# A change to a kernel

A Trainium2 kernel in raw Bass. Each change is traced through the code before it is run; then its result is given, and at the end why.

## The inputs

From the reference program:

~~~python
D_MODEL = 1024
BATCH = 1
SEQ = 256
DEPTH = 1
DEC_BATCH = 8
DEC_SEQ = 8
PAST_LEN = 2048
PAGE_SIZE = 128
HG_W = D_MODEL // 2
HG_DK = 128
HG_DV = 128
HG_H = HG_W // HG_DK
HG_CHUNK = 64
RW_W = D_MODEL - HG_W
RW_N = 64
RW_H = RW_W // RW_N
RW_DECAY_LORA = 64
RW_A_LORA = 64
RW_G_LORA = 128
HG_COLS = 2 * HG_H * HG_DK + 2 * HG_H * HG_DV
RW_COLS = 3 * RW_W + RW_DECAY_LORA + RW_A_LORA + RW_G_LORA
MIX_W = HG_H * HG_DV + RW_W
N_EXPERTS = 32
TOP_K = 4
D_FF = D_MODEL
SWIGLU_LIMIT = 7.0
SWIGLU_ALPHA = 1.702
MOE_BLOCK = 128
NORM_EPS = 1e-6
RW_GN_EPS = 64e-5
kernel_name = "hymba_style_hgrn2_rwkv7_moe_step"
F32 = jnp.float32
_drawn_inputs = setup_inputs
def setup_inputs(seed: int = 0) -> dict:
    key = jax.random.key(seed)
    keys = jax.random.split(key, 32)
    ks = iter([keys[j] for j in range(32)])
    def nrm(shape, s):
        return jax.random.normal(next(ks), shape, F32) * s
    L = DEPTH
    return {
        "x_prompt": nrm((BATCH, SEQ, D_MODEL), 1.0),
        "x_sample": nrm((DEC_BATCH, DEC_SEQ, D_MODEL), 1.0),
        "state_hgrn": nrm((L, DEC_BATCH, HG_H, HG_DK, HG_DV), 0.5),
        "state_rwkv": nrm((L, DEC_BATCH, RW_H, RW_N, RW_N), 0.2),
        "state_shift": nrm((L, DEC_BATCH, D_MODEL), 1.0),
        "norm_mix": 1.0 + nrm((L, D_MODEL), 0.05),
        "w_in": nrm((L, D_MODEL, HG_COLS + RW_COLS), D_MODEL ** -0.5),
        "lb_logits": nrm((L + 1, HG_H * HG_DK), 1.0),
        "hg_norm_w": 1.0 + nrm((L, HG_DV), 0.05),
        "rw_mu": jax.random.uniform(next(ks), (L, RW_COLS), F32, 0.0, 1.0),
        "rw_w0": nrm((L, RW_W), 0.5),
        "rw_w2": nrm((L, RW_DECAY_LORA, RW_W), 0.1),
        "rw_a0": nrm((L, RW_W), 0.1),
        "rw_a2": nrm((L, RW_A_LORA, RW_W), 0.1),
        "rw_g2": nrm((L, RW_G_LORA, RW_W), RW_G_LORA ** -0.5),
        "rw_k_k": 0.85 + nrm((L, RW_W), 0.05),
        "rw_k_a": 1.0 + nrm((L, RW_W), 0.05),
        "rw_r_k": nrm((L, RW_H, RW_N), 0.1),
        "rw_lnx_w": 1.0 + nrm((L, RW_W), 0.05),
        "rw_lnx_b": nrm((L, RW_W), 0.01),
        "w_out": nrm((L, MIX_W, D_MODEL), MIX_W ** -0.5),
        "norm_ffn": 1.0 + nrm((L, D_MODEL), 0.05),
        "w_router": nrm((L, D_MODEL, N_EXPERTS), D_MODEL ** -0.5),
        "b_router": nrm((L, N_EXPERTS), 0.01),
        "w_gate_up": nrm((L, N_EXPERTS, D_MODEL, 2 * D_FF), D_MODEL ** -0.5),
        "b_gate_up": nrm((L, N_EXPERTS, 2 * D_FF), 0.01),
        "w_down": nrm((L, N_EXPERTS, D_FF, D_MODEL), D_FF ** -0.5),
        "b_down": nrm((L, N_EXPERTS, D_MODEL), 0.01),
        "norm_final": 1.0 + nrm((D_MODEL,), 0.05),
    }
def setup_inputs(seed=0):
    import zlib
    import numpy as np
    out = dict(_drawn_inputs(seed))
    spreads = {}
    factors = {'rw_k_k': 3.363, 'b_gate_up': 8.0, 'b_down': 8.0}
    for name, (base, spread) in spreads.items():
        noise = np.random.default_rng([zlib.crc32(name.encode()), seed]).standard_normal(out[name].shape)
        drawn = base * np.exp(spread * noise) if base else spread * noise
        out[name] = __import__('jax').numpy.asarray(drawn.astype(out[name].dtype))
    for name, factor in factors.items():
        out[name] = (out[name] * factor).astype(out[name].dtype)
    return out
~~~

## The kernel

This version passes the check below. Parts that the changes do not touch are left out, as marked.

~~~python
import math
from contextlib import ExitStack
import concourse.bass as bass
from concourse import mybir
P = 128
F32 = mybir.dt.float32
F32R = mybir.dt.float32r
I32 = mybir.dt.int32
U32 = mybir.dt.uint32
ALU = mybir.AluOpType
ACT = mybir.ActivationFunctionType
AX = mybir.AxisListType
DM = 1024
KT = DM // P
NP_, NS, TS = 256, 8, 8
NT = NP_ + NS * TS
NTP = NT + NS
TOFF, TN = [0, 128, 256], [128, 128, 64]
HGH, RWH, RN = 4, 8, 64
WIN = 3840
WORDER = [(1, 0), (1, 1), (0, 0), (0, 1), (2, 0), (2, 1), (5, 0), (5, 1), (7, 0), (4, 0), (4, 1), (6, 0), (6, 1), (3, 0), (3, 1)]
NSLOT = 3
# ... lines 23 to 25 left out
RING = 24576
# ... lines 27 to 38 left out
LIMIT, ALPHA = 7.0, 1.702
LEVELS = [1, 2, 4, 8, 16, 32, 64]
# ... lines 41 to 48 stand in the diff
def proj_tiles():
    out = []
    for n, (g, u) in enumerate(WORDER):
# ... lines 52 to 55 left out
def psum_units():
    u, turn, ends = [], [0], []
    def add(stage, n=1, at=None, ended=True):
        k = sum(1 for s, _, _ in u if s == stage)
        for i in range(n):
            if at is None:
                u.append((stage, k + i, turn[0] % 8))
                turn[0] += 1
            else:
                u.append((stage, k + i, at[i]))
            if ended:
# ... lines 67 to 82 stand in the diff
            add("proj")
        if h < 64:
# ... lines 85 to 114 left out
    turn[0] = 7
# ... lines 116 to 217 left out
EW = 8
# ... lines 219 to 234 left out
    before, had = [], {}
# ... lines 236 to 240 left out
def build(nc, A, O):
    ctx = ExitStack()
    with ctx:
# ... lines 244 to 246 left out
        def S(name):
            if name not in sems:
                sems[name] = ctx.enter_context(nc.semaphore(name))
            return sems[name]
        def later(name, n, dt):
            return ctx.enter_context(nc.sbuf_tensor(name, [P, n], dt, side="right"))
        with nc.sbuf_tensor("hTb", [P, KT * NTP], F32, side="right") as hTb, \
                nc.sbuf_tensor("lor", [P, 6 * P], F32, side="right") as lorb:
# ... lines 255 to 260 left out
        ring = later("ring", RING, F32)
        def at(o, n):
            return ring[:, o:o + n]
        def slot(i):
            return at(2048 * (i % NSLOT), 2048).rearrange("p (c n) -> p c n", c=KT)
        W5 = HGH * NT
        mix = sb("mix", [P, 13 * W5])
        def marr(i):
            return mix[:, i * W5:(i + 1) * W5].rearrange("p (j t) -> p j t", t=NT)
        hq, hf, hk, hi, hg = (marr(i) for i in range(5))
        rr, rk, rv, rg, rs, ra, rkk, rbon = (marr(i) for i in range(5, 13))
# ... lines 272 to 275 left out
        hT = hTb[:, :].rearrange("p (c t) -> p c t", t=NTP)
        idg, idg2 = sb("idg", [P, P + 2 * NE]), sb("idg2", [64, 64 + NE])
        ident, ident64 = idg[:, NE:NE + P], idg2[:, NE:NE + 64]
# ... lines 279 to 282 left out
        ones = sb("ones", [P, P])
# ... lines 284 to 289 left out
        reset = rbon[:, 0, :]
# ... lines 291 to 302 stand in the diff
        w2a2 = sb("w2a2", [P, NE * 16])
        bgu = w2a2
        g2w = sb("g2w", [P, 512])
        st = sb("st", [P, 16])
# ... lines 307 to 311 left out
        def pcol(name, i=0):
            a, _ = PR[name]
            return par[:, a + i:a + i + 1]
        banks = [ctx.enter_context(nc.psum_tensor(f"bank{i}", [P, 512], F32)) for i in range(8)]
        def U(stage, k):
            return DONE[stage, k - 1]
        def bank(stage, i):
            return banks[BANK[UPOS[stage, i]]]
        ITOK, CBASE = 12288, 16384
# ... lines 321 to 324 left out
        hs = at(ITOK + 2560, 512).rearrange("p (h v) -> p h v", v=P)
        imask = at(ITOK + 3072, 1024).rearrange("p (b v) -> p b v", v=P)
        hs0 = at(8192, 4096).rearrange("p (b h v) -> p b h v", b=NS, h=HGH)
# ... lines 328 to 393 left out
        flag = sb("flag", [P, 2])
        flagi = sb("flagi", [1, 1], I32)
# ... lines 396 to 404 left out
        brows = hx[64:P, 2 * DM:3 * DM]
# ... lines 406 to 411 left out
        bdr = hx[64:64 + NE, 2 * DM:3 * DM]
# ... lines 413 to 427 left out
        def bc(ap, n):
# ... lines 429 to 437 left out
        def _(sync):
            def load(dst, src, name):
                sync.dma_start(dst, src).then_inc(S(name), 16)
            def params(name, src):
                a, k = PR[name]
                load(prow[a:a + k, :], src, "prow_in")
            xp, xs = A["x_prompt"], A["x_sample"]
            load(h[:, 0, :], xp[0, 0:P, :], "x0_wo0_in")
# ... lines 446 to 456 stand in the diff
                if n == 4:
                    sync.wait_ge(S("start_ready"), 5)
# ... lines 459 to 465 stand in the diff
                    load(w2a2[0:64, :], A["rw_w2"][0], "lora_in")
                    load(w2a2[64:128, :], A["rw_a2"][0], "lora_in")
                    load(g2w[:, :], A["rw_g2"][0], "lora_in")
                    load(hs0, A["state_hgrn"][0].rearrange("b h k v -> k b h v"), "hs0_in")
                if n == 4:
                    srw = A["state_rwkv"][0].rearrange("(b c) h v k -> c v b h k", c=2)
# ... lines 472 to 474 left out
                    load(wr[:, :, :], A["w_router"][0].rearrange("(c p) n -> p c n", p=P), "router_in")
                    load(brow[:, :], A["b_router"].broadcast_to([P, NE]), "router_in")
                    for x, r in enumerate((2, 4)):
                        load(nf2[x][:, :].rearrange("p (j r) -> p j r", r=r),
                             A["norm_ffn"][0].rearrange("(j p r) -> p j r", p=P, r=r), "router_in")
            w_out = A["w_out"][0].rearrange("(c p) n -> p c n", p=P)
# ... lines 481 to 487 stand in the diff
            load(h[:, 0, :], xp[0, 0:P, :], "x_in")
            load(h[:, 1, :], xp[0, P:2 * P, :], "x_in")
            wgu2 = A["w_gate_up"][0].rearrange("e (j p r) n -> p e j (r n)", j=4, r=2)
            wgu4 = A["w_gate_up"][0].rearrange("e (j p r) n -> p e j (r n)", j=2, r=4)
            wdn = A["w_down"][0].rearrange("e (p q) n -> p e (q n)", q=8)
# ... lines 493 to 497 left out
            def load_piece(k):
# ... lines 499 to 504 left out
                if k == NWS:
                    for x in range(2):
                        sync.wait_ge(S("unit_filled"), len(UNITS) + 1 + x)
# ... lines 508 to 513 left out
                if k >= len(PIECES) - 2:
                    load(wslot[k % NWS][:, 0:PIECE // 2], rows_in(kind, e, j)[:, 0:PIECE // 2], f"w{k % NWS}_in")
                    load(wslot[k % NWS][:, PIECE // 2:PIECE], rows_in(kind, e, j)[:, PIECE // 2:PIECE], ("mid_in", "end_in")[j])
                else:
                    load(wslot[k % NWS], rows_in(kind, e, j), f"w{k % NWS}_in")
# ... lines 519 to 535 stand in the diff
                        sync.wait_ge(S("w_used"), k)
                        with sync.Fori(0, NBLK - 1) as n:
                            with sync.Fori(0, NE) as x:
                                sync.wait_ge(S("over_step"), over(n * NE + x, 0))
                                for j in range(NGU):
                                    load(wslot[j], wgu4[:, x, j // 2, PIECE * (j % 2):PIECE * (j % 2) + PIECE], "over_in")
# ... lines 542 to 554 left out
            for tile in range(2):
                sync.wait_ge(S("y_done"), tile + 2)
                sync.dma_start(O[0][0, P * tile:P * tile + P, :], yrow[tile]).then_inc(S("y_out"), 16)
            sync.wait_ge(S("y_out"), 64)
        @block.gpsimd
        def _(pool):
            n = [0]
            def link(ins):
                n[0] += 1
                ins.then_inc(S("pool_chain"), 1)
                pool.wait_ge(S("pool_chain"), n[0])
# ... lines 566 to 569 left out
            g.memset(ones[:, :], 1.0).then_inc(S("ident_ready"), 1)
# ... lines 571 to 623 left out
            pool.wait_ge(S("rw_ready"), 1)
# ... lines 625 to 631 stand in the diff
                ins = g.tensor_copy(own_query(j), rkk[:, j, NP_:NT].rearrange("p (q t) -> p q t", t=TS))
            ins.then_inc(S("qm_ready"), 1)
            pool.wait_ge(S("unit_filled"), U("Rs", 2))
            for j in range(4):
# ... lines 636 to 645 stand in the diff
                for c in range(2):
# ... lines 647 to 655 stand in the diff
            def free(stage, i):
# ... lines 657 to 663 stand in the diff
                ins.then_inc(S("unit_filled"), 1)
            pe.wait_ge(S("ident_ready"), 1)
            def turn_rows(tile_, c_):
                tn_ = 72 if tile_ == 2 else P
                last_ = nc.tensor.transpose(bank("hT", c_)[:, P * tile_:P * tile_ + tn_], h[0:tn_, tile_, P * c_:P * c_ + P],
# ... lines 669 to 689 stand in the diff
                if c0 == 0:
                    pe.wait_ge(S(f"ring{chunk % NSLOT}"), 16 * (chunk // NSLOT + 1))
                    free("proj", n_)
# ... lines 693 to 700 stand in the diff
                for n_ in range(n0, n1):
                    proj_part(n_, 0, KT)
# ... lines 703 to 722 left out
            def sequences(stage, i, lhs, rhs):
                b_ = free(stage, i)
                for j_ in range(4):
                    p_ = j_ % 2
# ... lines 727 to 733 stand in the diff
                if i:
                    proj(12 + i, 13 + i)
# ... lines 736 to 778 left out
            proj(21, 22)
# ... lines 780 to 783 left out
            for x in range(8):
# ... lines 785 to 799 stand in the diff
                t0 = P + 64 * half
                for j in range(4):
                    last = mm(b[:, 256 + 64 * j:320 + 64 * j], hs[:, j, :], qp[:, j, t0:t0 + 64], start=False, stop=True,
                              skip_group_check=True)
                filled(last, "ho")
            proj_part(22, 4, 6)
# ... lines 806 to 1062 left out
            def chain(c):
# ... lines 1064 to 1066 left out
                pe.wait_ge(S("unit_filled"), U("Y0", 2))
# ... lines 1068 to 1093 left out
                        o_ = bank("xo", x)[64 * h_:64 * h_ + 64, :] if tile_ == 2 else bank("xo", x)[:, :]
# ... lines 1095 to 1111 left out
            def turn(x):
# ... lines 1113 to 1338 left out
            def scatter(p, u):
# ... lines 1340 to 1348 left out
                if p == 0:
                    tile_, half = OUT[u]
                    tn_, to_ = TN[tile_], TOFF[tile_]
                    for g in ((0, 1) if tile_ == 2 else (half,)):
                        o_ = o[64 * g:64 * g + 64, :] if tile_ == 2 else o[:, :]
                        last_ = mm(o_, gateT[:, to_:to_ + tn_], bdr[:, 512 * g:512 * g + 512], start=False, stop=True,
# ... lines 1355 to 1358 left out
            def gather_tile(n_, c0, c1):
# ... lines 1360 to 1366 stand in the diff
                filled(last_, "bias")
# ... lines 1368 to 1370 left out
            turn(4)
# ... lines 1372 to 1417 left out
            def up_chunks(e, c0, c1):
                q, part, p = e // 4, e % 4, (e - 3) // 2
                for c in range(c0, c1):
# ... lines 1421 to 1427 left out
                    if e == 2 and c == 0:
# ... lines 1429 to 1435 stand in the diff
                        gather((e + 3) // 4, (e + 3) % 4)
# ... lines 1437 to 1440 left out
            def expert(e):
# ... lines 1442 to 1451 left out
                else:
# ... lines 1453 to 1459 stand in the diff
                        pe.wait_ge(S("y_read"), EO - 1)
# ... lines 1461 to 1541 left out
        def _(act):
            a = nc.scalar.activation
            cp = nc.scalar.copy
            def wait_filled(stage, i):
                act.wait_ge(S("unit_filled"), U(stage, i + 1))
                return bank(stage, i)
            def ready(ins, stage):
                ins.then_inc(S(f"{stage}_ready"), 1)
            for nm, src in (("nm", A["norm_mix"].rearrange("a (c p) -> (a c) p", p=P)),
                            ("nf", A["norm_ffn"].rearrange("a (c p) -> (a c) p", p=P)),
                            ("mu", A["rw_mu"].rearrange("a (h p) -> (a h) p", p=P)),
                            ("w0", A["rw_w0"].rearrange("a (h p) -> (a h) p", p=P)),
# ... lines 1554 to 1560 stand in the diff
                r = TN[tile]
                act.wait_ge(S(("x0_wo0_in", "x1_wo1_in", "x_in")[tile]), (16, 16, 32)[tile])
                a(junk_mix[0:r, DM * tile:DM * tile + DM], h[0:r, tile, :], ACT.Square, accum_out=st[0:r, tile:tile + 1]).then_inc(S("ssq"), 1)
# ... lines 1564 to 1570 stand in the diff
                    ready(cp(dst[:, tile_, :], wait_filled(stage, tile_)[:, :]), stage)
                ready(cp(dsts[:, :, :], wait_filled(stage, 2)[:, 0:256].rearrange("p (j v) -> p j v", v=P)), stage)
            def masked(jj):
                if jj:
                    act.wait_ge(S("unit_filled"), U("hsend", 4))
# ... lines 1576 to 1584 left out
            for n, (j, _, _) in enumerate(PROJ):
                b = wait_filled("proj", n)
                if 12 <= j < 16 or j < 4:
                    if nraw >= 2:
                        act.wait_ge(S("raw_used"), nraw - 1)
                    dst = hq if j < 4 else hg
# ... lines 1591 to 1596 stand in the diff
                    ready(cp(hi[:, j - 8, :], b[:, 0:NT]), "proj")
                else:
                    if nraw >= 2:
                        act.wait_ge(S("raw_used"), nraw - 1)
                    ready(cp(raw[:, nraw % 2, :], b[:, 0:NTP]), "proj")
                    nraw += 1
                if n == 12:
                    state_tokens("itok", itok, itoks)
                    act.wait_ge(S("itok_ready"), 3)
                    act.wait_ge(S("consts_ready"), 1)
# ... lines 1607 to 1613 stand in the diff
                    ready(cp(atx[0:64, :, :], wait_filled("cross", 0)[0:64, :].rearrange("p (x t) -> p x t", t=64)), "cross")
                    act.wait_ge(S("lor_ready"), 2)
                    a(lor[0:64, 0, :], lor[0:64, 0, :], ACT.Tanh).then_inc(S("lora_act"), 1)
                    a(lor[:, 1, :], lor[:, 1, :], ACT.Sigmoid).then_inc(S("lora_act"), 1)
                if n == 19:
                    state_tokens("kstok", kstok, kstoks)
                    for j2 in range(4):
                        ready(a(rs[:, j2, :], wait_filled("wpre", j2)[:, 0:NT], ACT.Sigmoid, bias=pcol("w0", j2)), "wpre")
                    for j2 in range(4):
                        ready(a(ra[:, j2, :], wait_filled("apre", j2)[:, 0:NT], ACT.Sigmoid, bias=pcol("a0", j2)), "apre")
                    for j2 in range(4):
                        ready(cp(rg[:, j2, :], wait_filled("gpre", j2)[:, 0:NT]), "gpre")
                if n == 20:
                    for j2 in range(4):
                        ready(a(rkk[:, j2, :], wait_filled("kss", j2)[:, 0:NT], ACT.Sqrt), "kss")
                    ready(cp(hs[:, :, :], wait_filled("hs1", 0)[:, :].rearrange("p (h v) -> p h v", v=P)), "hs1")
                if n == 21:
# ... lines 1631 to 1633 left out
                    act.wait_ge(S("unit_filled"), U("kss", 4))
                    a(tB[:, :, :], tA[:, :, :], ACT.Exp, scale=EDEC).then_inc(S("exp_ready"), 1)
                    a(rs[:, :, :], rs[:, :, :], ACT.Exp, scale=-EDEC).then_inc(S("exp_ready"), 1)
                    act.wait_ge(S("exp_ready"), 1)
                    a(tA[:, :, :], tA[:, :, :], ACT.Exp, scale=-EDEC).then_inc(S("exp_ready"), 1)
# ... lines 1639 to 1652 left out
                if n == 23:
# ... lines 1654 to 1657 left out
                    for j2 in range(4):
                        ready(a(suf[:, j2, :], wait_filled("hvar", j2)[:, 0:NT], ACT.Sqrt, scale=1.0 / P, bias=epst[:, 0:1]),
                              "hvar")
                    for q in range(4):
                        b = wait_filled("s0t", q)
                        if q == 2:
                            act.wait_ge(S("unit_filled"), U("hos", 2))
# ... lines 1665 to 1693 left out
            act.wait_ge(S("unit_filled"), U("hsend", 8))
            act.wait_ge(S("Us_ready"), 1)
            for b_ in range(NS):
                a(at(ITOK, 2048).rearrange("p (j b v) -> p j b v", j=4, b=NS)[:, :, b_, :], us[:, :, :], ACT.Copy,
                  scale=seqm[:, b_:b_ + 1])
# ... lines 1699 to 1701 left out
            act.wait_ge(S("unit_filled"), U("ktok", 2))
# ... lines 1703 to 1709 left out
            for j in range(4):
                a(rg[:, j, :], rg[:, j, :], ACT.Copy, scale=pcol("lnw", j)).then_inc(S("gl_ready"), 1)
            def y_out(tile):
                act.wait_ge(S("y_chained"), 2 * tile + 1)
                act.wait_ge(S("unit_filled"), U("Y0", 2))
                src_ = bank("Y0", tile)[:, :].rearrange("p (a j t) -> p j a t", a=2, j=4)
                ready(cp(yy[tile].rearrange("p j (a t) -> p j a t", a=2), src_), "Y")
# ... lines 1717 to 1724 left out
            def row_norm(n):
# ... lines 1726 to 1730 left out
                a(rs1[0:tn, tile, 1:2], rs1[0:tn, tile, 0:1], ACT.Sqrt, scale=1.0 / DM, bias=epst[0:tn, 0:1]).then_inc(S("rms"), 1)
            def turned(x):
# ... lines 1733 to 1735 left out
                ready(cp(hT[:, 4 * w:4 * w + n, to:to + tn], wait_filled("h2T", x)[:, 0:n * tn].rearrange("p (c t) -> p c t", t=tn)),
# ... lines 1737 to 1740 left out
            def tokens_out(n):
                act.wait_ge(S("gathered"), n + 1)
                b = banks[4 + n if n < 4 else 5]
                for x in range(2):
                    c = 2 * (n % 4) + x
                    ins = a(xg[n // 4 % 2][:, 256 * c:256 * c + 256], b[:, 256 * x:256 * x + 256], ACT.Copy,
                            scale=nf2[int(n // 4 >= EW // 4)][:, c:c + 1])
# ... lines 1748 to 1776 left out
            def up_out(e):
                act.wait_ge(S("w_used"), PLACE["up", e, NGU - 1] + 1)
# ... lines 1779 to 1785 stand in the diff
                act.wait_ge(S("gathered"), NE + x + 1)
                ready(cp(o, banks[5][:, :]), "xg")
            def sigmoid(e):
                act.wait_ge(S("gate_ready"), e + 1)
                a(banks[3][:, :], gg, ACT.Sigmoid, scale=ALPHA).then_inc(S("sig_ready"), 1)
# ... lines 1791 to 1819 left out
            def expert(e):
                if e > 1:
                    down_out(e - 2)
                if e == EO:
                    with act.If(over_ > 0):
                        with act.Fori(0, NBLK - 1) as n:
                            with act.Fori(0, NE) as x:
# ... lines 1827 to 1835 left out
                                a(banks[3][:, :], gg, ACT.Sigmoid, scale=ALPHA).then_inc(S("over_step"), 1)
# ... lines 1837 to 1861 left out
                    gates_out(e // 2)
# ... lines 1863 to 1869 stand in the diff
            down_out(NE - 2)
            a(st[0:1, 12:13], st[0:1, 12:13], ACT.Sqrt)
            act.wait_ge(S("w_used"), len(PIECES))
            a(yhi[0:64, 1, :], banks[3][0:64, :], ACT.Copy, scale=gc[0:64, 1:2]).then_inc(S("y_read"), 1)
            def squares(tile, n, col):
                act.wait_ge(S("yres_done"), n)
                a(junk2[:, 0:accT[tile].shape[1]], accT[tile], ACT.Square, accum_out=st[:, col:col + 1]).then_inc(S("ssq"), 1)
            def root(dst, src):
                a(dst, src, ACT.Sqrt, scale=1.0 / DM, bias=epst[:, 0:1]).then_inc(S("rms"), 1)
# ... lines 1879 to 1889 left out
        def _(dve):
            v = nc.vector
            n = [0]
            def link(ins):
                n[0] += 1
                ins.then_inc(S("dve_chain"), 1)
                dve.wait_ge(S("dve_chain"), n[0])
            def signal(ins, name):
                ins.then_inc(S(name), 1)
            def wait_filled(stage, i):
                dve.wait_ge(S("unit_filled"), U(stage, i + 1))
                return bank(stage, i)
            v.memset(epst[:, 0:1], EPS)
# ... lines 1903 to 1925 stand in the diff
                signal(v.scalar_tensor_tensor(out=o, in0=o, scalar=st[r, tile:tile + 1], in1=gain_mix[r, :], op0=ALU.mult,
# ... lines 1927 to 1937 left out
                    ins_ = v.scalar_tensor_tensor(out=hg[:, j_ - 12, :], in0=hg[:, j_ - 12, :], scalar=pcol("gnw"),
                                                  in1=raw[:, i_, 0:NT], op0=ALU.mult, op1=ALU.mult)
                signal(ins_, "raw_used")
            def mix_tile(n_):
# ... lines 1942 to 1949 left out
                signal(v.scalar_tensor_tensor(out=dst_, in0=dif[:, :], scalar=pcol("mu", j_ - 16), in1=r_[:, 0:NT],
                                              op0=ALU.mult, op1=ALU.add), "raw_used")
                dve.wait_ge(S("raw_used"), nraw[0])
                if j_ >= 28:
                    link(v.memset(st[0:1, 15:16], 0.0))
                    v.memset(st[0:1, 15:16], 0.0).then_inc(S("lor_ready"), 1)
            def pairs(i):
                hh_ = LEVELS[i]
                if i >= 2:
                    dve.wait_ge(S("unit_filled"), U("lvl", i - 1))
                    if i - 2 <= 2:
                        dve.wait_ge(S("unit_filled"), U("seq", i - 1))
# ... lines 1962 to 1965 left out
            def widen(i):
                hh_ = LEVELS[i]
                (s0, _), (f0, f1) = halves_of(suf, hh_), halves_of(hf, hh_)
                dve.wait_ge(S("x_ready"), i + 1)
                link(v.tensor_tensor(s0, s0, f1[:, :, :, hh_ - 1:hh_].broadcast_to(list(s0.shape)), ALU.mult))
                link(v.tensor_tensor(f1, f1, f0[:, :, :, hh_ - 1:hh_].broadcast_to(list(f1.shape)), ALU.mult))
            for i in range(4):
                dve.wait_ge(S("proj_ready"), i + 1)
                if i == 0:
                    dve.wait_ge(S("lb_ready"), 1)
                    link(v.tensor_scalar(der[:, 4:8], der[:, 0:4], -1.0, 1.0, ALU.mult, ALU.add))
                link(v.tensor_scalar(hf[:, i, :], hf[:, i, :], der[:, 4 + i:5 + i], der[:, i:i + 1], ALU.mult, ALU.add))
                signal(v.tensor_scalar(hk[:, i, :], hf[:, i, :], -1.0, 1.0, ALU.mult, ALU.add), "hk_ready")
            for i in range(4):
# ... lines 1980 to 1984 left out
            for i, hh in enumerate(LEVELS):
# ... lines 1986 to 1988 left out
                else:
                    dve.wait_ge(S("unit_filled"), U("lvl", 6))
# ... lines 1991 to 2004 left out
            dve.wait_ge(S("unit_filled"), U("cross", 1))
# ... lines 2006 to 2026 left out
            v.memset(st[0:1, 14:15], 0.0).then_inc(S("cen_ready"), 1)
            v.memset(st[0:1, 13:14], 0.0).then_inc(S("cen_ready"), 1)
# ... lines 2029 to 2034 left out
                v.scalar_tensor_tensor(out=rkk[:, i, :], in0=rk[:, i, :], scalar=pcol("kk", i), in1=rkk[:, i, :],
                                       op0=ALU.mult, op1=ALU.mult).then_inc(S("hk_ready"), 1)
            for i in range(4):
                ins = v.tensor_scalar(rbon[:, i, :], ra[:, i, :], pcol("ka", i), der[:, 8 + i:9 + i], ALU.mult, ALU.add)
# ... lines 2039 to 2043 left out
                signal(v.scalar_tensor_tensor(out=rbon[:, i, :], in0=rr[:, i, :], scalar=pcol("rk", i), in1=rk[:, i, :],
                                              op0=ALU.mult, op1=ALU.mult), "rbon_in")
# ... lines 2046 to 2060 left out
            dve.wait_ge(S("unit_filled"), U("ho", 2))
# ... lines 2062 to 2084 left out
            def take_z(i):
                if i:
                    dve.wait_ge(S("unit_filled"), U("T", upto(i - 1)))
# ... lines 2088 to 2144 left out
            dve.wait_ge(S("unit_filled"), U("hos", 2))
# ... lines 2146 to 2156 left out
            dve.wait_ge(S("unit_filled"), U("R0", 2))
# ... lines 2158 to 2162 left out
            dve.wait_ge(S("unit_filled"), U("apre", 4))
# ... lines 2164 to 2167 left out
            dve.wait_ge(S("unit_filled"), U("Ys", 1))
# ... lines 2169 to 2180 left out
            def step_state(c):
                tile, a = c // 2, c % 2
                if c == 0:
                    dve.wait_ge(S("unit_filled"), U("S0", 1))
                else:
                    dve.wait_ge(S("chained"), c)
                src = bank("S0", a)[:, 256 * tile:256 * tile + 256].rearrange("p (j v) -> p j v", v=RN)
# ... lines 2188 to 2214 left out
            def out_add(x):
                tile, w = XO[x]
                b = wait_filled("xo", x)
# ... lines 2218 to 2283 left out
                signal(v.scalar_tensor_tensor(out=rbon[:, j, :], in0=rbon[:, j, :], scalar=pcol("lnb", j), in1=rg[:, j, :],
                                              op0=ALU.add, op1=ALU.mult), "bg_ready")
# ... lines 2286 to 2312 left out
            signal(v.tensor_copy(hT[:, 4 * w:4 * w + 4, to:to + tn], wait_filled("h2T", 4)[:, :].rearrange("p (c t) -> p c t", t=tn)),
# ... lines 2314 to 2319 left out
            b = bank("rank", 1)
# ... lines 2321 to 2327 stand in the diff
            select(1)
# ... lines 2329 to 2392 left out
            def expert(e):
                if e > 1:
                    down_low(e - 2)
                if e == EO:
                    with dve.If(over_ > 0):
                        dve.wait_ge(S("gathered"), NE)
                        dve.wait_ge(S("acc_added"), 5 * ((EO - 3) // 2))
                        v.memset(st[0:1, 13:14], 0.0).then_inc(S("over_step"), 1)
# ... lines 2401 to 2480 left out
~~~

## The check

Each version is built for the chip and then run in the instruction-level simulator with its race detector on. The run must end, and the outputs must be finite and agree with the reference within bounds. A version can fail by a data race, a semaphore race, a deadlock, NaN or inf, wrong values, a read of memory that it has not written, or a refusal by the build. The simulator fills memory that was never written with NaN and refuses most reads of bytes that still belong to an earlier tile.

## Change 1, to the kernel above

~~~diff
--- before.py
+++ after.py
@@ -41,8 +41,8 @@
 FAR = 4096.0
 PR = {}
 _n = 0
-for _name, _k in (("lb0", 4), ("lb1", 4), ("mu", 14), ("w0", 4), ("a0", 4), ("kk", 4), ("ka", 4), ("rk", 4),
-                  ("lnw", 4), ("lnb", 4), ("gnw", 1), ("nf", 8), ("nm", 8)):
+for _name, _k in (("nm", 8), ("lb0", 4), ("lb1", 4), ("mu", 14), ("w0", 4), ("a0", 4), ("kk", 4), ("ka", 4), ("rk", 4),
+                  ("lnw", 4), ("lnb", 4), ("gnw", 1), ("nf", 8)):
     PR[_name] = (_n, _k)
     _n += _k
 NPAR = _n
@@ -67,16 +67,14 @@
                 ends.append((stage, k + i))
     def end(stage, k):
         ends.append((stage, k))
-    add("params", ended=False)
-    add("bc", ended=False)
-    add("hT", KT, ended=False)
-    for c in range(6):
-        end("hT", c)
-    end("params", 0)
-    end("bc", 0)
-    end("hT", 6)
-    end("hT", 7)
-    add("proj", 13)
+    add("nmT", 1, (0,))
+    add("hT", KT, (1, 2, 3, 4, 5, 6, 7, 0))
+    add("proj", 1, (1,), ended=False)
+    add("bc", 1, (2,))
+    add("params", 1, (3,))
+    end("proj", 0)
+    turn[0] = 3
+    add("proj", 12)
     add("itok", 3)
     for i, h in enumerate(LEVELS):
         if i:
@@ -291,12 +289,12 @@
         iota = sb("iota", [P, (NBLK + 2) * CAP])
         epst = sb("epst", [P, 2])
         gain_mix, junk_mix = mix[:, 11 * W5:11 * W5 + DM], mix[:, 5 * W5:5 * W5 + 3 * DM]
-        rdiag = mix[:, 9 * W5:9 * W5 + 3 * P].rearrange("p (a t) -> p a t", t=P)
+        rwide = mix[:, 9 * W5:9 * W5 + 3 * P].rearrange("p (a t) -> p a t", t=P)
         rrow = mix[:, 8 * W5:8 * W5 + NTP]
-        prow = hTb[:, 2 * DM:2 * DM + P]
         par = sb("par", [P, NPAR])
         der = sb("der", [P, 12])
         raw = sb("raw", [P, 2, NTP])
+        prow = raw[:, 0, 0:P]
         dif = hx[:, 2 * W5:2 * W5 + NT]
         iotai = lor[:, :, :].rearrange("p a t -> p (a t)")[:, 0:(NBLK + 2) * CAP].bitcast(I32)
         junk = hTb[:, DM:2 * DM]
@@ -446,11 +444,14 @@
             load(h[:, 1, :], xp[0, P:2 * P, :], "x1_wo1_in")
             load(h[0:64, 2, :], xs.rearrange("b t d -> (b t) d"), "x_in")
             load(h[64:72, 2, :], A["state_shift"][0], "x_in")
+            w_in = A["w_in"][0].rearrange("(c p) n -> p c n", p=P)
+            g, u = WORDER[0]
+            for x in range(2):
+                load(slot(0)[:, 4 * x:4 * x + 4, :], w_in[:, 4 * x:4 * x + 4, 512 * g + 256 * u:512 * g + 256 * u + 256], ("ring0", "w00_bdr_in")[x])
             params("lb0", A["lb_logits"][0:1, :].rearrange("a (h p) -> (a h) p", p=P))
             params("lb1", A["lb_logits"][1:2, :].rearrange("a (h p) -> (a h) p", p=P))
             for nm, src in (("kk", "rw_k_k"), ("ka", "rw_k_a"), ("lnw", "rw_lnx_w"), ("lnb", "rw_lnx_b")):
                 params(nm, A[src].rearrange("a (h p) -> (a h) p", p=P))
-            w_in = A["w_in"][0].rearrange("(c p) n -> p c n", p=P)
             for n, (g, u) in enumerate(WORDER):
                 if n >= NSLOT:
                     sync.wait_ge(S("unit_filled"), U("proj", 2 * (n - NSLOT) + 2))
@@ -459,7 +460,8 @@
                     sync.dma_start(O[4][0], h[P - 1:P, 1, :]).then_inc(S("shift_out"), 16)
                     for b in range(NS):
                         sync.dma_start(O[7][0, b:b + 1, :], h[TS * b + TS - 1:TS * b + TS, 2, :]).then_inc(S("shift_out"), 16)
-                load(slot(n), w_in[:, :, 512 * g + 256 * u:512 * g + 256 * u + 256], f"ring{n % NSLOT}")
+                if n:
+                    load(slot(n), w_in[:, :, 512 * g + 256 * u:512 * g + 256 * u + 256], f"ring{n % NSLOT}")
                 if n == 1:
                     load(gain_mix, A["norm_mix"].broadcast_to([P, DM]), "gain_in")
                 if n == 2:
@@ -481,7 +483,7 @@
             sync.wait_ge(S("unit_filled"), U("proj", 28))
             load(wo[0], w_out[:, 0:4, :], "x0_wo0_in")
             bg = A["b_gate_up"][0].rearrange("e (c f) -> (e c) f", c=2)
-            sync.wait_ge(S("hgrn_out"), 32)
+            sync.wait_ge(S("hgrn_pst_out"), 32)
             sync.wait_ge(S("unit_filled"), U("S0", 2))
             load(wo[1], w_out[:, 4:8, :], "x1_wo1_in")
             load(h[0:64, 2, :], xs.rearrange("b t d -> (b t) d"), "x_in")
@@ -519,17 +521,17 @@
             sync.wait_ge(S("unit_filled"), U("Y0", 2))
             for k in (0, 1, 3, 5):
                 load_piece(k)
-            load(brows, bg, "brow_in")
+            load(brows, bg, "nm_brow_in")
             sync.wait_ge(S("unit_filled"), U("logit", 2))
             load_piece(2)
             sync.wait_ge(S("unit_filled"), U("xo", 5))
             for k in (4, 6, 7):
                 load_piece(k)
             sync.wait_ge(S("unit_filled"), U("bias", 1))
-            load(bdr, A["b_down"][0], "bdr_in")
+            load(bdr, A["b_down"][0], "w00_bdr_in")
             for k in range(NWS, len(PIECES)):
                 if k == 60:
-                    sync.wait_ge(S("flag_ready"), 1)
+                    sync.wait_ge(S("first_flag_ready"), 2)
                     over_ = sync.value_load(flagi[0:1, 0:1], min_val=0, max_val=1)
                 if k == PLACE["up", EO, 0]:
                     with sync.If(over_ > 0):
@@ -625,7 +627,7 @@
             g.tensor_copy(hx[:, 0:2 * W5].rearrange("p (x t) -> p x t", t=64), mC[:, 6:7, :].broadcast_to([P, 2 * W5 // 64, 64]))\
                 .then_inc(S("eye_ready"), 1)
             pool.wait_ge(S("hs2_ready"), 1)
-            pool.dma_start(O[2][0, 0].rearrange("h k v -> k h v"), hs[:, :, :]).then_inc(S("hgrn_out"), 16)
+            pool.dma_start(O[2][0, 0].rearrange("h k v -> k h v"), hs[:, :, :]).then_inc(S("hgrn_pst_out"), 16)
             pool.wait_ge(S("unit_filled"), U("s0t", 4))
             link(g.memset(at(6144, 2048), 0.0))
             for j in range(4):
@@ -636,10 +638,10 @@
                 ins = g.tensor_copy(own_query(j), rr[:, j, NP_:NT].rearrange("p (q t) -> p q t", t=TS))
             ins.then_inc(S("qm_ready"), 1)
             pool.wait_ge(S("hsend_ready"), 8)
-            pool.dma_start(O[5][0].rearrange("b h k v -> k b h v"), hs0).then_inc(S("hgrn_out"), 16)
+            pool.dma_start(O[5][0].rearrange("b h k v -> k b h v"), hs0).then_inc(S("hgrn_pst_out"), 16)
             pool.wait_ge(S("pst_ready"), 1)
             pool.dma_start(O[3][0, 0].rearrange("h v k -> v h k"), pout[:, :].rearrange("p (h k) -> p h k", k=RN))\
-                .then_inc(S("prompt_state_out"), 16)
+                .then_inc(S("hgrn_pst_out"), 16)
             ors = O[6][0].rearrange("(b c) h v k -> c v b h k", c=2)
             for q in range(4):
                 pool.wait_ge(S("sout_ready"), q + 1)
@@ -647,9 +649,8 @@
                     pool.dma_start(ors[c][:, q], sout[q][64 * c:64 * c + 64].rearrange("p j (h k) -> p (j h) k", h=2))\
                         .then_inc(S("rwkv_out"), 16)
             pool.wait_ge(S("shift_out"), 16 * (NS + 1))
-            pool.wait_ge(S("prompt_state_out"), 16)
             pool.wait_ge(S("rwkv_out"), 128)
-            pool.wait_ge(S("hgrn_out"), 32)
+            pool.wait_ge(S("hgrn_pst_out"), 48)
         @block.tensor
         def _(pe):
             mm = nc.tensor.matmul
@@ -657,7 +658,7 @@
                 n_ = UPOS[stage, i]
                 if BEFORE[n_] is not None:
                     s, k, _ = UNITS[BEFORE[n_]]
-                    s, k = {"params": ("params", 1), "bc": ("params", 2), "S0": ("S", k + 2), "Y0": ("Y", k), "xo": ("xo", k + 1)}.get(s, (s, k))
+                    s, k = {"nmT": ("params", 1), "bc": ("params", 2), "params": ("params", 3), "hT": (("hT", "hTo")[k % 2], k // 2), "S0": ("S", k + 2), "Y0": ("Y", k), "xo": ("xo", k + 1)}.get(s, (s, k))
                     pe.wait_ge(S(f"{s}_ready"), k + 1)
                 return banks[BANK[n_]]
             def filled(ins, stage):
@@ -669,21 +670,13 @@
                                             ident[0:tn_, 0:tn_])
                 if tile_ == 2:
                     filled(last_, "hT")
+            pe.wait_ge(S("nm_brow_in"), 16)
+            filled(nc.tensor.transpose(bank("nmT", 0)[:, 0:KT], prow[0:KT, :], ident[0:KT, 0:KT]), "nmT")
             for tile in range(3):
                 pe.wait_ge(S(("x0_wo0_in", "x1_wo1_in", "x_in")[tile]), (16, 16, 32)[tile])
-                for c in range(6):
-                    turn_rows(tile, c)
-            pe.wait_ge(S("prow_in"), 16 * 13)
-            filled(nc.tensor.transpose(bank("params", 0)[:, 0:NPAR], prow[0:NPAR, :], ident[0:NPAR, 0:NPAR]), "params")
-            b = free("bc", 0)
-            for tile in range(3):
-                tn = 72 if tile == 2 else P
-                pe.wait_ge(S("start_ready"), tile + 1)
-                last = mm(b[:, P * tile:P * tile + tn], ones[0:tn, :], rdiag[0:tn, tile, 0:tn], start=True, stop=True)
-            filled(last, "bc")
-            for c in (6, 7):
-                free("hT", c)
-                for tile in range(3):
+                for c in range(KT):
+                    if tile == 0:
+                        free("hT", c)
                     turn_rows(tile, c)
             def proj_part(n_, c0, c1):
                 j, chunk, k = PROJ[n_]
@@ -693,8 +686,14 @@
                 b_, nn = bank("proj", n_), NTP if j >= 16 else NT
                 for c in range(c0, c1):
                     if n_ == 0:
-                        pe.wait_ge(S("hT_ready"), c + 1)
+                        pe.wait_ge(S(("hT_ready", "hTo_ready")[c % 2]), c // 2 + 1)
+                        if c == 4:
+                            pe.wait_ge(S("w00_bdr_in"), 16)
+                    if n_ == 1:
+                        pe.wait_ge(S("hT_ready"), KT // 2 + c + 1)
                     last_ = mm(b_[:, 0:nn], slot(chunk)[:, c, P * k:P * k + P], hT[:, c, 0:nn], start=(c == 0), stop=(c == KT - 1))
+                    if n_ == 0 and c < KT - 1:
+                        last_.then_inc(S("raw_ho_part"), 1)
                 if c1 == KT:
                     filled(last_, "proj")
             def proj(n0, n1):
@@ -727,7 +726,19 @@
                     last_ = mm(b_[64 * p_:64 * p_ + 64, 64 * (j_ // 2):64 * (j_ // 2) + 64], lhs[:, j_, NP_:NT],
                                rhs[:, j_, NP_:NT], start=True, stop=True)
                 filled(last_, stage)
-            proj(0, 13)
+            proj_part(0, 0, 2)
+            b = free("bc", 0)
+            for tile in range(3):
+                tn = TN[tile]
+                pe.wait_ge(S("start_ready"), tile + 1)
+                last = nc.tensor.transpose(b[:, P * tile:P * tile + tn], rwide[0:tn, tile, :], ident[0:tn, 0:tn])
+            filled(last, "bc")
+            proj_part(0, 2, 4)
+            free("params", 0)
+            pe.wait_ge(S("prow_in"), 16 * 12)
+            filled(nc.tensor.transpose(bank("params", 0)[:, 0:NPAR], prow[0:NPAR, :], ident[0:NPAR, 0:NPAR]), "params")
+            proj_part(0, 4, KT)
+            proj(1, 13)
             pe.wait_ge(S("proj_ready"), 12)
             state_tokens("itok", hi)
             for i, hh in enumerate(LEVELS):
@@ -785,15 +796,15 @@
                 tile, w, hd = x // 4, slice(64 * x, 64 * x + 64), slice(P * (x % 4), P * (x % 4) + P)
                 mm(b0[:, w], itok[0:64, tile, hd], at_[0:64, x, :], start=(x == 0), stop=(tile == 0), skip_group_check=True)
                 last = mm(b1[:, w], itok[64:128, tile, hd], at_[64:128, x, :], start=(x == 0), stop=False, skip_group_check=True)
-            last.then_inc(S("ho_part"), 1)
+            last.then_inc(S("raw_ho_part"), 1)
             proj_part(22, 0, 2)
-            pe.wait_ge(S("ho_part"), 1)
+            pe.wait_ge(S("raw_ho_part"), KT)
             for x in range(8):
                 tile, w, hd = x // 4, slice(64 * x, 64 * x + 64), slice(P * (x % 4), P * (x % 4) + P)
                 last = mm(b1[:, w], itok[0:64, tile, hd], atx[0:64, x, :], start=False, stop=(tile == 0), skip_group_check=True)
-            last.then_inc(S("ho_part"), 1)
+            last.then_inc(S("raw_ho_part"), 1)
             proj_part(22, 2, 4)
-            pe.wait_ge(S("ho_part"), 2)
+            pe.wait_ge(S("raw_ho_part"), KT + 1)
             pe.wait_ge(S("hs1_ready"), 1)
             pe.wait_ge(S("qp_ready"), 1)
             for half, b in enumerate((b0, b1)):
@@ -1360,7 +1371,7 @@
                 for c_ in range(c0, c1):
                     gather_chunk(first_chunk(c_), c_, TORD[n_:n_ + 1], n_ == 0 and c_ % 2 == 0)
             def turn_bias():
-                pe.wait_ge(S("brow_in"), 16)
+                pe.wait_ge(S("nm_brow_in"), 32)
                 b_ = free("bias", 0)
                 for q_ in range(8):
                     last_ = nc.tensor.transpose(b_[:, 64 * q_:64 * q_ + 64], brows[:, q_:DM:8], ident[64:P, 64:P])
@@ -1429,7 +1440,7 @@
                         gates_turned()
                     if e % 2 and e > 1:
                         if c == 0 and e == 3:
-                            pe.wait_ge(S("bdr_in"), 16)
+                            pe.wait_ge(S("w00_bdr_in"), 32)
                         if 2 <= c <= 6:
                             scatter(p, c - 2)
                     if 0 < e < NE - 3 and c == (2 if part == 0 else 7):
@@ -1453,7 +1464,7 @@
                     turn_up(e)
             for e in range(NE - 1):
                 if e == 8:
-                    pe.wait_ge(S("flag_ready"), 1)
+                    pe.wait_ge(S("first_flag_ready"), 2)
                     over_ = pe.value_load(flagi[0:1, 0:1], min_val=0, max_val=1)
                 if e == EO:
                     with pe.If(over_ > 0):
@@ -1554,7 +1565,7 @@
                             ("a0", A["rw_a0"].rearrange("a (h p) -> (a h) p", p=P)),
                             ("rk", A["rw_r_k"][0].rearrange("(j h) n -> j (h n)", h=2)), ("gnw", A["hg_norm_w"])):
                 n0, k = PR[nm]
-                act.dma_start(prow[n0:n0 + k, :], src).then_inc(S("prow_in"), 16)
+                act.dma_start(prow[n0:n0 + k, :], src).then_inc(S("nm_brow_in" if nm == "nm" else "prow_in"), 16)
             act.wait_ge(S("params_ready"), 1)
             a(st[0:1, 12:13], st[0:1, 12:13], ACT.Sqrt)
             for tile in range(3):
@@ -1564,7 +1575,12 @@
             act.wait_ge(S("ssq"), 3)
             a(st[:, 0:2], st[:, 0:2], ACT.Sqrt, scale=1.0 / DM, bias=epst[:, 0:1])
             a(st[0:64, 2:3], st[0:64, 2:3], ACT.Sqrt, scale=1.0 / DM, bias=epst[0:64, 0:1]).then_inc(S("rms"), 1)
-            act.wait_ge(S("params_ready"), 4)
+            act.wait_ge(S("params_ready"), 2)
+            for c in range(1, KT, 2):
+                b = wait_filled("hT", c)
+                cp(hT[:, c, NT:NTP], b[:, NT:NTP])
+                a(hT[:, c, 0:NT], b[:, 0:NT], ACT.Copy, scale=pcol("nm", c)).then_inc(S("hTo_ready"), 1)
+            act.wait_ge(S("params_ready"), 5)
             a(der[:, 0:4], der[:, 0:4], ACT.Sigmoid).then_inc(S("lb_ready"), 1)
             def state_tokens(stage, dst, dsts):
                 for tile_ in range(2):
@@ -1591,6 +1607,9 @@
                     a(dst[:, j % 4, :], b[:, 0:NT], ACT.Sigmoid)
                     ready(cp(raw[:, nraw % 2, 0:NT], b[:, 0:NT]), "proj")
                     nraw += 1
+                elif n == 0:
+                    act.wait_ge(S("first_flag_ready"), 1)
+                    ready(a(hf[:, 0, :], hf[:, 0, :], ACT.Sigmoid), "proj")
                 elif j < 8:
                     ready(a(hf[:, j - 4, :], b[:, 0:NT], ACT.Sigmoid), "proj")
                 elif j < 12:
@@ -1607,7 +1626,7 @@
                     masked(0)
                 if n == 17:
                     act.wait_ge(S("raw_used"), 8)
-                    act.wait_ge(S("hT_ready"), KT)
+                    act.wait_ge(S("hT_ready"), KT // 2 + KT)
                     for j2 in range(4):
                         a(tB[:, j2, :], rk[:, j2, :], ACT.Square, scale=pcol("kk", j2)).then_inc(S("ksq"), 1)
                 if n == 18:
@@ -1779,7 +1798,7 @@
                 if e:
                     act.wait_ge(S("gu_turned"), 2 * e)
                 else:
-                    act.wait_ge(S("prompt_state_out"), 16)
+                    act.wait_ge(S("hgrn_pst_out"), 48)
                 cp(gs, banks[0][:, :]).then_inc(S("gu_read"), 1)
                 cp(us_, banks[1][:, :]).then_inc(S("gu_read"), 1)
             def gain_out(x, o):
@@ -1863,7 +1882,7 @@
                 sigmoid(e)
             for e in range(NE):
                 if e == 8:
-                    act.wait_ge(S("flag_ready"), 1)
+                    act.wait_ge(S("first_flag_ready"), 2)
                     over_ = act.value_load(flagi[0:1, 0:1], min_val=0, max_val=1)
                 expert(e)
             gates_out(NPAIR - 1)
@@ -1903,23 +1922,34 @@
             v.memset(epst[:, 1:2], GN_EPS)
             v.memset(st[:, :], 1.0).then_inc(S("params_ready"), 1)
             dve.wait_ge(S("ident_ready"), 1)
+            v.tensor_copy(par[:, 0:KT], wait_filled("nmT", 0)[:, 0:KT]).then_inc(S("params_ready"), 1)
+            dve.wait_ge(S("params_ready"), 2)
+            def turned_rows(c):
+                b_ = wait_filled("hT", c)
+                v.tensor_copy(hT[:, c, NT:NTP], b_[:, NT:NTP])
+                signal(v.tensor_scalar(hT[:, c, 0:NT], b_[:, 0:NT], pcol("nm", c), None, ALU.mult), "hT_ready")
+            turned_rows(0)
             dve.wait_ge(S("rms"), 1)
             link(v.reciprocal(st[:, 0:3], st[:, 0:3]))
             for tile in range(3):
-                tn = 72 if tile == 2 else P
-                signal(v.tensor_scalar(rdiag[0:tn, tile, 0:tn], ident[0:tn, 0:tn], st[0:tn, tile:tile + 1], None, ALU.mult), "start_ready")
-            b = wait_filled("params", 0)
-            v.tensor_copy(par[:, :], b[:, 0:NPAR]).then_inc(S("params_ready"), 1)
-            v.tensor_copy(rrow, wait_filled("bc", 0)[:, 0:NTP]).then_inc(S("params_ready"), 1)
-            dve.wait_ge(S("params_ready"), 3)
-            for c in range(KT):
-                b = wait_filled("hT", c)
-                v.tensor_copy(hT[:, c, NT:NTP], b[:, NT:NTP])
-                signal(v.scalar_tensor_tensor(out=hT[:, c, 0:NT], in0=b[:, 0:NT], scalar=pcol("nm", c), in1=rrow[:, 0:NT],
-                                              op0=ALU.mult, op1=ALU.mult), "hT_ready")
-            link(v.tensor_tensor(der[:, 0:4], par[:, 0:4], par[:, 4:8], ALU.subtract))
+                tn = TN[tile]
+                signal(v.tensor_scalar(rwide[0:tn, tile, :], ones[0:tn, :], st[0:tn, tile:tile + 1], None, ALU.mult), "start_ready")
+            for c in range(2, KT, 2):
+                turned_rows(c)
+            v.tensor_copy(rrow[:, 0:NT], wait_filled("bc", 0)[:, 0:NT]).then_inc(S("params_ready"), 1)
+            v.tensor_copy(par[:, KT:NPAR], wait_filled("params", 0)[:, KT:NPAR]).then_inc(S("params_ready"), 1)
+            dve.wait_ge(S("params_ready"), 4)
+            l0, l1 = PR["lb0"][0], PR["lb1"][0]
+            link(v.tensor_tensor(der[:, 0:4], par[:, l0:l0 + 4], par[:, l1:l1 + 4], ALU.subtract))
             v.tensor_scalar(der[:, 8:12], par[:, PR["ka"][0]:PR["ka"][0] + 4], -1.0, 1.0, ALU.mult, ALU.add)\
                 .then_inc(S("params_ready"), 1)
+            for c in range(KT):
+                if c < KT - 1:
+                    dve.wait_ge(S("raw_ho_part"), c + 1)
+                else:
+                    dve.wait_ge(S("unit_filled"), U("proj", 1))
+                signal(v.tensor_tensor(hT[:, c, 0:NT], hT[:, c, 0:NT], rrow[:, 0:NT], ALU.mult), "hT_ready")
+            signal(v.tensor_tensor(hf[:, 0, :], wait_filled("proj", 0)[:, 0:NT], rrow[:, 0:NT], ALU.mult), "first_flag_ready")
             dve.wait_ge(S("gain_in"), 16)
             for r, tile in ((slice(96, 128), 1), (slice(0, 64), 2)):
                 o = h[r, tile, :]
@@ -2321,7 +2351,7 @@
             v.tensor_reduce(flag[0:1, 0:1], b[0:1, 96:96 + NE], AX.X, ALU.max).then_inc(S("rank_ready"), 1)
             dve.wait_ge(S("rank_ready"), 3)
             link(v.tensor_scalar(flag[0:1, 1:2], flag[0:1, 0:1], CAP + 0.5, None, ALU.is_gt))
-            v.tensor_copy(flagi[0:1, 0:1], flag[0:1, 1:2]).then_inc(S("flag_ready"), 1)
+            v.tensor_copy(flagi[0:1, 0:1], flag[0:1, 1:2]).then_inc(S("first_flag_ready"), 1)
             dve.wait_ge(S("top_exp"), 3)
             for tile in range(3):
                 gates(tile)
~~~

### Trace

1. Hunks in order.
- The `PR` order moves `nm` to columns 0..7.
- `psum_units` gains `nmT` (bank 0), places hT in banks 1..7,0, proj 0 in bank 1, bc in 2, params in 3, and sets `turn[0] = 3`.
- `rdiag` becomes `rwide`; `prow` moves from `hTb` to `raw[:, 0, 0:P]`.
- Sync splits slot 0 over `ring0` and `w00_bdr_in`; brow and bdr loads share `nm_brow_in` and `w00_bdr_in`; the flag waits become `first_flag_ready` 2.
- The three state stores (hs, hs0, pout) all increment `hgrn_pst_out`; sync waits 32, pool and act wait 48.
- PE transposes nm first, splits proj 0 around bc and params, and counts `raw_ho_part`.
- ACT turns odd hT chunks (`hTo_ready`); DVE turns even ones, rescales hT later, and scales proj 0 into `hf`.

2. Is the bank order consistent with the PE order? The ends run nmT, hT 0..7, bc, params, proj 0, giving counts 1, 2..9, 10, 11, 12. PE fills in that order: nmT, then hT on tile 2 for c 0..7, bc, params, then proj 0 at c1 == KT. The next twelve proj units start at turn 3: proj 1 in bank 3, proj 6 in bank 0, proj 7 in bank 1, proj 12 in bank 6. The turn ends at 15, and 15 % 8 = 7; the old end was 23 % 8 = 7. Later placements keep their start.

3. Does `free` wait for the right reader? hT 7 follows nmT: params_ready 2, the nmT copy. proj 0 follows hT 0: hT_ready 1. bc follows hT 1: hTo_ready 1. params follows hT 2: hT_ready 2. proj 1 follows params: params_ready 4. proj 2 follows hT 3: hTo_ready 2. proj 8 follows bc: params_ready 3. DVE increments params_ready at memset, nmT, bc, params, der, so 1..5 match. proj 7 follows proj 0 through proj_ready 1, which ACT raises only after `first_flag_ready` 1, hence after DVE has read bank 1.

4. Who writes `prow` before it is read? nm goes to rows 0..7 under `nm_brow_in` 16. The others are six sync loads (lb0, lb1, kk, ka, lnw, lnb) and six ACT loads (nf, mu, w0, a0, rk, gnw), so `16 * 12` is exact. NPAR is 67 rows. The first `raw` write by ACT follows a filled proj unit, which lies beyond the params unit, so the transpose has read `prow` by then. Column 0..7 goes to `par` early, 8..66 later, and `l0, l1` follow the moved names.

5. Does the start deadlock? PE needs hT_ready 1 and hTo_ready 1 for chunks 0 and 1. ACT gives hTo after its own squares and params_ready 2. DVE turns chunk 0, waits `rms`, makes three `rwide` tiles, then turns 2, 4, 6. PE transposes bc after start_ready 1..3. Nothing DVE waits on here needs a later DVE step. Sync's start_ready 5 waits for the gain step, whose gain load is issued at n == 1 with no wait. The cycle is absent.

6. Is `rwide` sound? `ones[0:tn, :]` times `st` gives [tn, 128] with equal columns; its transpose is [128, tn], each column holding one token's factor. Tiles fill columns 0..319 and only `0:NT` is copied. `ones` is the instruction that raises `ident_ready`, which DVE waited on. The span 11520..11904 lies clear of junk_mix (6400..9472), rrow (10240..10568) and gain_mix (14080..15104).

7. In-place rescaling of hT: DVE multiplies chunk c after `raw_ho_part` c+1, for c = 0..6, and after proj 0 is filled for c = 7. PE increments on the matmul that read chunk c; that matmul had itself waited on hT_ready or hTo_ready, so an odd chunk's ACT write also comes first. proj 1 then waits hT_ready 4+c+1, 5 at first, 8 at c = 3, 12 at c = 7; DVE supplies 4+8 = 12. The total also matches ACT's `KT // 2 + KT`. proj 0 used unscaled rows, and its product is multiplied by `rrow` per token before Sigmoid, which is the same value.

8. `raw_ho_part` has 7 increments in proj 0, so the first ho increment makes 8 = KT and the second 9 = KT + 1. All come from PE in order; the waits close.

9. Merged load semaphores. `w00_bdr_in`: bdr is issued after the bias unit, which PE fills long after it passed the wait for 16. `nm_brow_in`: brow is issued after Y0 2, likewise behind PE's wait for 16. `first_flag_ready`: both increments are by DVE in order, and ACT must pass 1 before the projections go on. `ring0` gets its 16 from half 0, and slot reuse at n = 3 makes 32 as before.

10. `hgrn_pst_out`: which stores can make 32? Pool issues hs after `hs2_ready`, hs0 after `hsend_ready` 8, then waits only `pst_ready` 1 and issues pout onto the same semaphore. It does not wait for hs0 to land. Sync has
`sync.wait_ge(S("hgrn_pst_out"), 32)`
before `load(wo[1], ...)`. Formerly only hs and hs0 fed the counter, so 32 was its full total and meant both. Now the total is 48: hs with pout, or partial increments of hs0 and pout, also reach 32.

11. Could pool order save it? The Trainium skill's DMA page says that completion is not FIFO per issuing engine, and that each of up to 16 engines posts its own +1; two DMAs in flight on one semaphore can pass an intermediate wait before the first has landed. hs0 moves 4096 floats on each of 128 partitions, so it is the long store, and pout the later one.

12. Could `pst_ready` itself lie behind the sync wait? That needs the prompt state to depend on a load that SP issues after this wait, for example on `x1_wo1_in` reaching 32, if PE ran an xo matmul with `wo[1]` ahead of the last state step. The printed state code waits on `S0` and `chained`, neither of which names `wo[1]`; the lines that raise `pst_ready` and the order of xo are left out. The other wait there, `U("S0", 2)`, is met before the chain and gives no order to pout.

13. The waits for 48 by pool and by ACT's `up_out(0)` are full totals, so they are unambiguous and cover the old prompt-state guard.

14. Weighing: the new start traces cleanly in banks, counts and values. The remaining fault is the wait for 32 of 48 on `hgrn_pst_out`, which different increments can meet; the race detector would probably name that before any data is damaged. A pass would need an order through unprinted lines. The forecast is a semaphore race, held with moderate confidence.

Verdict before the run: it fails with a semaphore race (chance of passing: 39 in 100).

### Result

The version failed with a semaphore race.

~~~text
SemaphoreRace: Pool (I-595) increments semaphore 116:hgrn_pst_out from 32 to 48 and is not ordered after SP (I-120)'s wait for it >= 32, which can be met by Pool (I-579) (incremented it to 16), Pool (I-593) (incremented it to 32) and also by Pool (I-593) (incremented it to 32) and this update: on hardware the wait may pass after either.
~~~

## Trying a fix

Step 10 found it: SP's wait for 32 (I-120) counts the hs store (I-579, to 16) and the hs0 store (I-593, to 32), while the pout store (I-595, 32 to 48) is ordered after neither. Pool must see 32 before it issues pout.

~~~diff
--- before.py
+++ after.py
@@ -640,4 +640,5 @@
             pool.wait_ge(S("hsend_ready"), 8)
             pool.dma_start(O[5][0].rearrange("b h k v -> k b h v"), hs0).then_inc(S("hgrn_pst_out"), 16)
+            pool.wait_ge(S("hgrn_pst_out"), 32)
             pool.wait_ge(S("pst_ready"), 1)
             pool.dma_start(O[3][0, 0].rearrange("h v k -> v h k"), pout[:, :].rearrange("p (h k) -> p h k", k=RN))\
~~~

With the new wait, all 16 increments of hs and of hs0 come before pout is issued, so 32 again means both stores. An increment ordered after the counted ones is safe, and the totals of 48 stay. Pool waits only for its own two earlier stores, so no new cycle arises. The other merged counters have an order by steps 8 and 9. A fault after this point of the run may still be hidden. Chance of passing: 90 in 100.

The patched version passed the check.

The pass confirms that Pool's wait for 32 before pout cures the race and keeps the shared counter; the patched version was not run on a chip. "Pool must see 32 before it issues pout" is too strong: an order after SP's wait, or a counter of its own for pout, would do too. The patch gives up the overlap of `pout` with the hs and hs0 stores.

## Why change 1 failed

A wait for at least a count is safe from a further increment when that increment is ordered after the wait or after the increments that the wait counted; the rule is that of the race check. Before the change `hgrn_out` had 32 as its full total and the store of `pout` had `prompt_state_out` to itself, which protected the wait.

On a chip the early passing is real: the Trainium skill's DMA page says two DMAs in flight on one semaphore can fill each other's count. Harm is likely if `wo[1]` covers bytes that hs or hs0 still reads; the definition of `wo` is not printed, and this was not run.

The trace in hindsight. Step 10 decided it by asking which stores can make 32 once the total is 48, and step 11 supplied the completion rule. The message's second set is the whole of hs0 with pout, 16 + 16, hs missing; step 10 listed hs with pout and partial increments, the same fault. Step 12 left open whether unprinted xo lines order pout behind the wait; the message settles that they do not. The patched version passed with the start and the other merged counters of steps 2 to 9 untouched, so no second fault showed there. Steps 12 and 14 rested in part on left-out lines.

To carry over. When a change merges completion semaphores of several DMAs, recheck every wait on the merged name: one below the new total may not be safe unless the further DMA is ordered after that wait or after the increments it counts, since issue order does not give completion order.
